# A change to a kernel

A Trainium2 kernel in raw Bass. Each change is traced through the code before it is run; then its result is given, and at the end why.

## The inputs

From the reference program:

~~~python
D_MODEL = 1024
BATCH = 1
SEQ = 1024
DEPTH = 1
DEC_BATCH = 8
DEC_SEQ = 16
PAST_LEN = 256
CHUNK = 64
Q_BLOCK = 128
RET_HEADS = 8
RET_HD = 64
FOX_HEADS = 8
FOX_HD = 64
D_RET = RET_HEADS * RET_HD
D_FOX = FOX_HEADS * FOX_HD
D_MIX = D_RET + D_FOX
IN_COLS = 4 * D_RET + 3 * D_FOX + FOX_HEADS
SPLITS = [D_RET, 2 * D_RET, 3 * D_RET, 4 * D_RET, 4 * D_RET + D_FOX, 4 * D_RET + 2 * D_FOX, 4 * D_RET + 3 * D_FOX]
ROPE_BASE = 10000.0
N_KEYS = 128
N_EXPERTS = N_KEYS * N_KEYS
PEER_HEADS = 8
PEER_DKEY = 256
PEER_HALF = PEER_DKEY // 2
PEER_TOPK = 16
PEER_BLOCK = 128
EPS = 1e-6
kernel_name = 'retention_fox_peer_streaming_step'
F32 = jnp.float32
_drawn_inputs = setup_inputs
def setup_inputs(seed: int = 0) -> dict:
    key = jax.random.key(seed)
    ks = jax.random.split(key, 20)
    nrm = jax.random.normal
    return {
        'x_prompt': nrm(ks[0], (BATCH, SEQ, D_MODEL), F32),
        'x_sample': nrm(ks[1], (DEC_BATCH, DEC_SEQ, D_MODEL), F32),
        'cache_fox_k': nrm(ks[2], (DEPTH, DEC_BATCH, PAST_LEN, FOX_HEADS, FOX_HD), F32),
        'cache_fox_v': nrm(ks[3], (DEPTH, DEC_BATCH, PAST_LEN, FOX_HEADS, FOX_HD), F32),
        'cache_fox_logf': jax.nn.log_sigmoid(2.0 + nrm(ks[4], (DEPTH, DEC_BATCH, PAST_LEN, FOX_HEADS), F32)),
        'state_ret': 0.5 * nrm(ks[5], (DEPTH, DEC_BATCH, RET_HEADS, RET_HD, RET_HD), F32),
        'norm1_g': 1.0 + 0.02 * nrm(ks[6], (DEPTH, D_MODEL), F32),
        'w_in': nrm(ks[7], (DEPTH, D_MODEL, IN_COLS), F32) * (D_MODEL ** -0.5),
        'b_f': 2.0 + 0.5 * nrm(ks[8], (DEPTH, FOX_HEADS), F32),
        'fox_qn_g': 1.0 + 0.02 * nrm(ks[9], (DEPTH, FOX_HEADS, FOX_HD), F32),
        'fox_kn_g': 1.0 + 0.02 * nrm(ks[10], (DEPTH, FOX_HEADS, FOX_HD), F32),
        'ret_out_g': 1.0 + 0.02 * nrm(ks[11], (DEPTH, RET_HEADS, RET_HD), F32),
        'fox_out_g': 1.0 + 0.02 * nrm(ks[12], (DEPTH, FOX_HEADS, FOX_HD), F32),
        'w_out': nrm(ks[13], (DEPTH, D_MIX, D_MODEL), F32) * (D_MIX ** -0.5),
        'norm2_g': 1.0 + 0.02 * nrm(ks[14], (DEPTH, D_MODEL), F32),
        'peer_wq': nrm(ks[15], (DEPTH, D_MODEL, PEER_HEADS * PEER_DKEY), F32) * (D_MODEL ** -0.5),
        'peer_keys': nrm(ks[16], (DEPTH, 2, PEER_HEADS, N_KEYS, PEER_HALF), F32) * (PEER_HALF ** -0.5),
        'peer_u': nrm(ks[17], (DEPTH, N_EXPERTS, D_MODEL), F32) * (D_MODEL ** -0.5),
        'peer_v': nrm(ks[18], (DEPTH, N_EXPERTS, D_MODEL), F32) * (PEER_HEADS ** -0.5),
    }
def setup_inputs(seed=0):
    import zlib
    import numpy as np
    out = dict(_drawn_inputs(seed))
    spreads = {}
    factors = {'fox_qn_g': 3.387,
     'fox_kn_g': 2.723,
     'ret_out_g': 12.222,
     'fox_out_g': 7.645,
     'norm2_g': 7.889}
    for name, (base, spread) in spreads.items():
        noise = np.random.default_rng([zlib.crc32(name.encode()), seed]).standard_normal(out[name].shape)
        drawn = base * np.exp(spread * noise) if base else spread * noise
        out[name] = __import__('jax').numpy.asarray(drawn.astype(out[name].dtype))
    for name, factor in factors.items():
        out[name] = (out[name] * factor).astype(out[name].dtype)
    return out
~~~

## The kernel

This version passes the check below. Parts that the changes do not touch are left out, as marked.

~~~python
import math
import numpy as np
import concourse.bass as bass
from concourse import mybir
from contextlib import ExitStack
F32 = mybir.dt.float32
BF16 = mybir.dt.bfloat16
U32 = mybir.dt.uint32
I32 = mybir.dt.int32
ALU = mybir.AluOpType
ACT = mybir.ActivationFunctionType
AX = mybir.AxisListType
P = 128
D = 1024
KC = D // P
NP_TOK, NB, NS, PAST = 1024, 8, 16, 256
TILES = (NP_TOK + NB * NS) // P
PT = NP_TOK // P
ST = PT
NH, HD = 8, 64
GW = NH * HD
# ... lines 22 to 24 left out
TOPK, NKEY, PH = 16, 128, 8
GELU_C = 2.0 * math.sqrt(2.0 / math.pi)
def emit(nc, a):
    ctx = ExitStack()
    with ctx:
        def sb(name, shape, dt=F32):
            return ctx.enter_context(nc.sbuf_tensor(name, shape, dt))
        def flat(name, n):
            return sb(name, [P, n])
        Hreg = flat("Hreg", KC * P * TILES)
        Wreg = flat("Wreg", 2 * KC * GW)
        Rreg = flat("Rreg", 4 * TILES * GW)
        mixo = sb("mixo", [P, TILES, 2 * GW])
        Xreg = flat("Xreg", 4384)
# ... lines 39 to 45 left out
        ident = sb("ident", [P, P])
# ... lines 47 to 66 left out
        small = sb("small", [P, 64])
        def bc(ap, shape):
            return ap.to_broadcast(shape)
# ... lines 70 to 81 left out
                def sem(name):
                    used.append(nc.alloc_semaphore(f"{name}_{len(phases)}"))
                    return used[-1]
# ... lines 85 to 180 left out
        RQ, RK, RV, RG, FQ, FK, FV = range(7)
        def projection(groups):
            def body(block, sem, ps):
# ... lines 184 to 296 left out
                def _(act):
# ... lines 298 to 314 left out
                    for n, (g, t) in enumerate(steps):
# ... lines 316 to 326 left out
                        if g == RG:
# ... lines 328 to 334 left out
                            nc.scalar.activation(tmp[:, 2 + m % 2, :], z[n % 3][:, :], ACT.Exp,
                                                 scale=-1.0).then_inc(gate_exp, 1)
# ... lines 337 to 347 left out
                def _(pool):
                    steps_done = 0
                    for m, n in enumerate(normed):
# ... lines 351 to 357 left out
                        ins = nc.gpsimd.tensor_tensor(small[:, 32 + o:40 + o], small[:, 16 + o:24 + o],
# ... lines 359 to 367 left out
                def _(dve):
                    count = [0]
                    def link(ins):
                        count[0] += 1
                        ins.then_inc(link_sem, 1)
                        dve.wait_ge(link_sem, count[0])
# ... lines 374 to 382 left out
                    for n, (g, t) in enumerate(steps):
                        zn = z[n % 3][:, :]
                        kind = 0 if t < PT else 1
                        if g in (RQ, RK):
# ... lines 387 to 402 left out
                            if g == RQ:
                                if m >= 2:
                                    dve.wait_ge(tr_done, m - 1)
                                dst = tmp[:, 6 + m % 2, :]
                            else:
                                dst = kn[:, t, :]
# ... lines 409 to 412 left out
                        if g in (RG, FQ, FK):
# ... lines 414 to 430 left out
                            else:
# ... lines 432 to 437 left out
                                if g == FQ:
                                    if mt >= 2:
                                        dve.wait_ge(tr_done, mt - 1)
                                    dst = tmp[:, 6 + mt % 2, :]
                                else:
                                    dst = kn[:, t, :]
# ... lines 444 to 446 left out
        def phase_retention(block, sem, ps):
# ... lines 448 to 466 left out
            def _(sp):
# ... lines 468 to 482 left out
            def _(pe):
# ... lines 484 to 544 left out
            def _(dve):
                count = [0]
                def link(ins):
                    count[0] += 1
                    ins.then_inc(link_sem, 1)
                    dve.wait_ge(link_sem, count[0])
# ... lines 551 to 587 left out
            def _(act):
# ... lines 589 to 599 left out
        def phase_fox(block, sem, ps):
# ... lines 601 to 641 left out
            def _(sp):
# ... lines 643 to 659 left out
            def _(pe):
                def decay_rows(m):
                    h, half = m // 2, m % 2
# ... lines 663 to 785 left out
            def _(act):
                def rows(m):
                    act.wait_ge(cb_mm, m + 1)
                    h, half = m // 2, m % 2
# ... lines 790 to 795 left out
                for n in range(NSTEP + 2):
# ... lines 797 to 803 left out
                    if n < NSTEP:
# ... lines 805 to 808 left out
                        nc.scalar.activation(pr[:, n % 2, 0:w], sN[:, n % 2, 0:w], ACT.Exp, bias=mn[:, n % 4, 0:1],
                                             scale=-1.0, accum_out=mn[:, n % 4, 1:2]).then_inc(exp_done, 1)
# ... lines 811 to 817 left out
                def sample_exp(b):
# ... lines 819 to 821 left out
                    nc.scalar.activation(pn, S2[b % 2], ACT.Exp, bias=mn[:, 0, 0:1], scale=-1.0,
                                         accum_out=mn[:, 0, 1:2]).then_inc(sexp, 1)
# ... lines 824 to 838 left out
            def _(pool):
# ... lines 840 to 842 left out
            def _(dve):
# ... lines 844 to 847 left out
                nc.vector.tensor_tensor_scan(out=cs, data0=ones[0:64, 0:272], data1=lfs,
                                             initial=0.0, op0=ALU.mult, op1=ALU.add).then_inc(cs_done, 1)
# ... lines 850 to 856 left out
                def finish_outputs(r, half):
                    dve.wait_ge(otr_mm, 2 * r + half + 1)
                    dve.wait_ge(rl_done, PT * (2 * r + 2))
                    c = GW + 2 * r * HD
                    nc.vector.tensor_tensor(
# ... lines 862 to 864 left out
                        ALU.mult).then_inc(ofin, 1)
                for n in range(NSTEP + 3):
                    if n < NSTEP:
# ... lines 868 to 873 left out
                        nc.vector.tensor_tensor_reduce(out=sN[:, n % 2, 0:w], in0=sp_[n % 2][:, 0:w],
                                                       in1=cB[:, h % 2, 0:w], scale=1.0, scalar=3e38,
                                                       op0=ALU.add, op1=ALU.min,
                                                       accum_out=mn[:, n % 4, 0:1]).then_inc(ttr_done, 1)
# ... lines 878 to 900 left out
                def sample_softmax(b):
# ... lines 902 to 904 left out
                    nc.vector.reciprocal(mn[:, 0, 2:3], mn[:, 0, 1:2]).then_inc(srl, 1)
# ... lines 906 to 908 left out
                    nc.vector.tensor_scalar(pns, pn, mn[:, 0, 2:3], None, ALU.mult).then_inc(spn, 1)
# ... lines 910 to 919 left out
        wout = Wreg[:, :].rearrange("p (k c) -> p k c", k=KC)
        NSEG = 2 * PH
# ... lines 922 to 943 stand in the diff
            fidx = Xreg[:, X0 + 512:X0 + 768].rearrange("p (s n) -> p s n", s=NSEG)
            cval = Xreg[:, X0 + 768:X0 + 896].rearrange("p (h n) -> p h n", h=PH)
            ci = Xreg[:, X0 + 896:X0 + 1024].bitcast(U32).rearrange("p (h n) -> p h n", h=PH)
            cia = Xreg[:, X0 + 1024:X0 + 1152].bitcast(U32)
            cif = Xreg[:, X0 + 1152:X0 + 1408].rearrange("p (a n) -> p a n", a=2)
            idxf = cif[:, 0, :]
            sel = Xreg[:, X0 + 1408:X0 + 1664].rearrange("p (a n) -> p a n", a=2)
# ... lines 951 to 960 stand in the diff
            yp = ps("yp", [P, D])
# ... lines 962 to 966 left out
            xn = [mixo[:, t, :] for t in range(TILES)]
# ... lines 968 to 970 left out
            w_in, x_in, wq_in = [sem(f"w_in{k}") for k in range(KC)], [sem("x_in0"), sem("x_in1")], sem("wq_in")
            sq_done, ss_done, rs_done, mix_done = sem("sq_done"), sem("ss_done"), sem("rs_done"), sem("mix_done")
            t_mm, ev_a, ev_v, y_mm, x1_done = sem("t_mm"), sem("ev_a"), sem("ev_v"), sem("y_mm"), sem("x1_done")
# ... lines 974 to 995 stand in the diff
                    sp.dma_start(wout[:, k, :], a["w_out"][0, k * P:(k + 1) * P, :]).then_inc(w_in[k], 16)
                for t in range(2):
                    sp.dma_start(xt[t], a["x_prompt"][0, t * P:(t + 1) * P, :]).then_inc(x_in[t], 16)
                sp.dma_start(grow[:, :], a["norm2_g"].partition_broadcast(P)
                             .rearrange("p a c -> p (a c)")).then_inc(g2_in, 16)
# ... lines 1001 to 1006 stand in the diff
                    sp.wait_ge(xn_done, t + 1)
                    sp.dma_start(a["xn"][t], xn[t]).then_inc(xn_out[t % 2], 16)
                    if t + 2 < TILES:
                        sp.wait_ge(x1_out[t % 2], 16 * (t // 2 + 1))
                        src = a["x_prompt"][0, (t + 2) * P:(t + 3) * P, :] if t + 2 < PT else \
                            a["x_sample"].rearrange("b t d -> (b t) d")
                        sp.dma_start(xt[t % 2], src).then_inc(x_in[t % 2], 16)
# ... lines 1014 to 1030 stand in the diff
                            a["y_prompt"][0, (t - 1) * P:t * P, :]
                        sp.dma_start(dst, xb).then_inc(out_done, 16)
                        sp.wait_ge(out_done, 16 * t)
                        if t < TILES:
# ... lines 1035 to 1063 stand in the diff
                        rsqrt(small[:, 60:61], small[:, 58:59], small[:, 56:57], 1.0 / D, nhalf[:, 0:1], xrs)
                    for m in (2 * t, 2 * t + 1):
                        if m < TILES:
                            o = 8 * (m % 2)
                            pool.wait_ge(ss_done, m + 1)
                            rsqrt(small[:, 32 + o:40 + o], small[:, 16 + o:24 + o], small[:, o:o + 8], 1.0 / HD,
                                  nhalf[:, :], rs_done)
# ... lines 1071 to 1086 stand in the diff
                    act.wait_ge(R["xt_mm"], t + 1)
                    nc.scalar.copy(xT[:, 0:4, :], tp[:, 0:4, :])
                    nc.scalar.copy(xT[:, 4:8, :], tp[:, 4:8, :]).then_inc(R["xt_ev"], 1)
                def copy_q(t, b):
                    act.wait_ge(R["q_mm"], 4 * t + b + 1)
                    nc.scalar.copy(qsb[:, b % 2, :], qflat[b % 2]).then_inc(R["q_cp"], 1)
                def evacuate_q(t, b):
                    act.wait_ge(R["qt_mm"], 4 * t + b + 1)
                    nc.scalar.copy(qTs[:, 4 * b:4 * b + 4, :], spp[b % 2][:, :, :]).then_inc(R["q_ev"], 1)
                def move_q(t, part):
                    for f, b in QUERY_STEPS[part]:
                        (copy_q if f == "q" else evacuate_q)(t, b)
                def evacuate_s(t, b):
                    act.wait_ge(R["s_mm"], 4 * t + b + 1)
                    nc.scalar.copy(sc[:, 4 * b:4 * b + 4, :], spp[b][:, :, :]).then_inc(R["s_ev"], 1)
# ... lines 1102 to 1125 stand in the diff
                        act.wait_ge(xrs, t)
                    nc.scalar.activation(xn[t], xt[t % 2], ACT.Square, accum_out=small[:, 56:57]).then_inc(xsq, 1)
                for t in range(TILES + 2):
                    if 1 <= t <= TILES:
                        act.wait_ge(t_mm, t)
                        nc.scalar.copy(mT[t - 1][:, 0:4, :], tp[:, 0:4, :]).then_inc(ev_a, 1)
# ... lines 1132 to 1142 left out
                    for m in (2 * t, 2 * t + 1):
                        if m < TILES:
# ... lines 1145 to 1174 stand in the diff
                    for k in range(KC):
                        last = nc.tensor.transpose(tp[:, k, :], src[:, k * P:(k + 1) * P], ident[:, :])
                    last.then_inc(R["xt_mm"], 1)
                def query(t, b):
                    if b == 0:
                        pe.wait_ge(R["xt_ev"], t + 1)
                    if b >= 2:
                        pe.wait_ge(R["q_cp"], 4 * t + b - 1)
                    elif t >= 1:
                        pe.wait_ge(R["s_ev"], 4 * t)
                    for k in range(KC):
                        last = nc.tensor.matmul(qflat[b % 2], xT[:, k, :], wq[:, k, 512 * b:512 * b + 512],
                                                start=(k == 0), stop=(k == KC - 1))
                    last.then_inc(R["q_mm"], 1)
                def turn_q(t, b):
                    pe.wait_ge(R["q_cp"], 4 * t + b + 1)
                    if b >= 2:
                        pe.wait_ge(R["q_ev"], 4 * t + b - 1)
                    for i in range(4):
                        last = nc.tensor.transpose(spp[b % 2][:, i, :], qsb[:, b % 2, i * P:(i + 1) * P], ident[:, :])
                    last.then_inc(R["qt_mm"], 1)
                def queries(t, part):
                    for f, b in QUERY_STEPS[part]:
                        (query if f == "q" else turn_q)(t, b)
                def key_scores(t):
                    pe.wait_ge(R["q_ev"], 4 * t + 4)
                    for b in range(4):
                        for i in range(4):
                            s = 4 * b + i
# ... lines 1204 to 1229 stand in the diff
                        pe.wait_ge(ev_a, t)
                        pe.wait_ge(ev_v, t)
# ... lines 1232 to 1235 left out
                for t in range(TILES):
                    pe.wait_ge(ev_a, t + 1)
                    pe.wait_ge(ev_v, t + 1)
                    if t == ROUTE0:
                        pe.wait_ge(xn_done, 1)
                        turn_x(0, xn[0])
                        pe.wait_ge(R["xt_ev"], 1)
                    if t + 1 < TILES:
                        turn_mix(t + 1)
                    if t == ROUTE0 + 1:
                        pe.wait_ge(wq_in, 16 * (KC + 1))
# ... lines 1247 to 1250 left out
                        pe.wait_ge(R["s_ev"], 4)
                    if t >= 2:
                        pe.wait_ge(x1_done, t - 1)
                    for c in range(2):
                        for k in range(KC):
                            if t == 0 and c == 0:
                                pe.wait_ge(w_in[k], 16)
                            last = nc.tensor.matmul(oy[t % 2][c], mT[t][:, k, :], wout[:, k, 512 * c:512 * c + 512],
# ... lines 1259 to 1317 stand in the diff
                def rlink(ins):
                    rcount[0] += 1
                    ins.then_inc(R["rlink"], 1)
                    dve.wait_ge(R["rlink"], rcount[0])
                def route(t):
                    cand2 = sc2.rearrange("p (h a) n -> p h (a n)", a=2)
                    dve.wait_ge(R["s_ev"], 4 * t + 4)
# ... lines 1325 to 1375 left out
                    for h in range(PH):
                        last = nc.vector.max_index(ci[:, h, 8:16], cval[:, h, 8:16], cand2[:, h, :])
                        if h in (2, 5):
                            yield
# ... lines 1380 to 1385 stand in the diff
                    rlink(nc.vector.tensor_scalar(cia, cflat, 15, None, ALU.bitwise_and))
                    rlink(nc.vector.tensor_copy(cif[:, 1, :], cia))
# ... lines 1388 to 1391 left out
                    for half in range(2):
# ... lines 1393 to 1395 left out
                        rlink(nc.vector.tensor_tensor(oh4, oh4, bc(f4[:, :, half, :].unsqueeze(2),
                                                                   [P, PH, TOPK, TOPK]), ALU.mult))
# ... lines 1398 to 1417 stand in the diff
                    o = 8 * (t % 2)
                    dve.wait_ge(sq_done, t + 1)
                    nc.vector.tensor_reduce(small[:, o:o + 8], heads(sq), AX.X, ALU.add).then_inc(ss_done, 1)
                    dve.wait_ge(rs_done, t + 1)
                    nc.vector.tensor_tensor(heads(mixo[:, t, GW:]), heads(mixo[:, t, GW:]),
                                            bc(small[:, 32 + o:40 + o].unsqueeze(2), [P, NH, HD]),
                                            ALU.mult).then_inc(vlink, 1)
                    dve.wait_ge(vlink, t + 1)
                    nc.vector.tensor_tensor(mixo[:, t, GW:], mixo[:, t, GW:], gain_fox[:, :],
                                            ALU.mult).then_inc(mix_done, 1)
                first = route(0)
                for t in range(TILES + 2):
                    if 1 <= t <= TILES:
                        dve.wait_ge(t_mm, t)
                        nc.vector.tensor_copy(mT[t - 1][:, 4:8, :], tp[:, 4:8, :]).then_inc(ev_v, 1)
                    if t >= 2:
# ... lines 1434 to 1443 left out
                        nc.vector.scalar_tensor_tensor(out=xn[m], in0=xt[m % 2], scalar=small[:, 60:61],
                                                       in1=grow[:, :], op0=ALU.mult, op1=ALU.mult).then_inc(xn_done, 1)
# ... lines 1446 to 1450 left out
                            next(first, None)
                dve.wait_ge(xn_done, TILES)
# ... lines 1453 to 1474 stand in the diff
        program(phase_retention)
        program(projection([RG, FQ, FK, FV]))
# ... lines 1477 to 1479 left out
def shape_constants():
# ... lines 1481 to 1508 left out
    return {
        "c_ident": np.eye(P, dtype=f),
        "c_causal": causal.astype(f), "c_masks": np.concatenate([maskq, maskn], axis=1).astype(f),
         "c_cos": np.cos(ang).astype(f),
        "c_nsin": (-np.sin(ang)).astype(f), "c_psin": np.sin(ang).astype(f),
# ... lines 1514 to 1523 stand in the diff
         ("new_fox_k_s", (1, NB, NS, NH, HD)), ("new_fox_v_s", (1, NB, NS, NH, HD)),
         ("new_fox_logf_s", (1, NB, NS, NH)), ("new_state_ret_s", (1, NB, NH, HD, HD))]
def kernel(**inputs):
# ... lines 1527 to 1529 left out
    data = {n: np.ascontiguousarray(inputs[n]) for n in _DIRECT}
    data["cache_lf_t"] = np.ascontiguousarray(
        np.asarray(inputs["cache_fox_logf"])[0].transpose(0, 2, 1).reshape(NB * NH, PAST))
    data["keys_t"] = np.ascontiguousarray(
# ... lines 1534 to 1539 stand in the diff
        arrays[f"in_{name}"] = v
        a[name] = nc.dram_tensor(f"in_{name}", v.shape, mybir.dt.from_np(v.dtype), kind="ExternalInput").ap()
    for name, shape in _OUTS:
        a[name] = nc.dram_tensor(f"out_{name}", shape, F32, kind="ExternalOutput").ap()
    a["xn"] = nc.dram_tensor("xn_scratch", (TILES, P, D), F32, kind="Internal").ap()
    a["x1"] = nc.dram_tensor("x1_scratch", (TILES, P, D), F32, kind="Internal").ap()
# ... lines 1546 to 1548 left out
~~~

## The check

Each version is built for the chip and then run in the instruction-level simulator with its race detector on. The run must end, and the outputs must be finite and agree with the reference within bounds. A version can fail by a data race, a semaphore race, a deadlock, NaN or inf, wrong values, a read of memory that it has not written, or a refusal by the build. The simulator fills memory that was never written with NaN and refuses most reads of bytes that still belong to an earlier tile.

## Change 1, to the kernel above

~~~diff
--- before.py
+++ after.py
@@ -922,22 +922,18 @@
         wq = Rreg[:, 0:KC * 2048].rearrange("p (k c) -> p k c", k=KC)
         keysT = Rreg[:, 16384:18432].rearrange("p (s n) -> p s n", s=NSEG)
         def phase_peer(block, sem, ps):
-            NU = NV = 8
-            VQ = NV // 4
-            NW = 16
-            xcur = [Hreg[:, i * D:(i + 1) * D] for i in range(2)]
-            xb = Hreg[:, 3 * D:4 * D]
-            idxV = Hreg[:, 2 * D:2 * D + 3 * P].bitcast(I32).rearrange("p (a n) -> p a n", a=3)
-            wT = Hreg[:, 2 * D + 3 * P:2 * D + 4 * P]
+            NR = 8
+            xrep = Hreg[:, 0:4 * D].rearrange("p (j d) -> p j d", j=4)
             xT = Hreg[:, 4096:5120].rearrange("p (k n) -> p k n", k=KC)
             qTs = Hreg[:, 5120:7168].rearrange("p (s n) -> p s n", s=NSEG)
             sc = Hreg[:, 7168:9216].rearrange("p (s n) -> p s n", s=NSEG)
             sc2 = qTs
             mflat = mixo[:, :, :].rearrange("p t c -> p (t c)")
-            vb = mflat[:, 0:NV * D].rearrange("p (s d) -> p s d", s=NV)
-            ub = Wreg[:, 0:NU * D].rearrange("p (s d) -> p s d", s=NU)
-            idxU = Xreg[:, 0:2 * P].bitcast(I32)
-            gate2 = Xreg[:, 2 * P:4 * P]
+            xb = mflat[:, 8 * D:9 * D]
+            ring = [Wreg[:, 2 * i * D:2 * (i + 1) * D] for i in range(4)] + [mflat[:, 2 * i * D:2 * (i + 1) * D]
+                                                                             for i in range(4)]
+            idxH = Xreg[:, 0:2 * P].bitcast(I32).rearrange("p (a k j) -> p a k j", a=2, j=4)
+            gateH = Xreg[:, 2 * P:4 * P].rearrange("p (a k j) -> p a k j", a=2, j=4)
             X0 = 4 * P
             vals = Xreg[:, X0:X0 + 256].rearrange("p (s n) -> p s n", s=NSEG)
             idx = Xreg[:, X0 + 256:X0 + 512].bitcast(U32).rearrange("p (s n) -> p s n", s=NSEG)
@@ -951,10 +947,13 @@
             ef = Xreg[:, X0 + 1664:X0 + 1792].rearrange("p (h n) -> p h n", h=PH)
             ssum = Xreg[:, X0 + 1792:X0 + 1808]
             cand = Xreg[:, X0 + 1808:X0 + 3856].rearrange("p (h n) -> p h n", h=PH)
-            wz = sb("wz", [P, 32 * NW + 32])
+            xns = cand.rearrange("p h n -> p (h n)")[:, 1024:2048]
+            strips = sb("strips", [P, 2, 4, 32])
             dots = sb("dots", [P, 2, P])
             diag = sb("diag", [P, 4, P])
-            g1, g2, gx, gw = (diag[:, i, :] for i in range(4))
+            gel = sb("gel", [P, 2, 4, 4])
+            gate = sb("gate", [P, P])
+            e32 = sb("e32", [P, 32])
             tp = ps("btp", [P, 8, P])
             qp = [ps(f"qp{i}", [P, 4, P]) for i in range(2)]
             spp = [ps(f"spp{i}", [P, 4, P]) for i in range(2)] + qp
@@ -974,22 +973,17 @@
             pstep, vlink, g2_in = sem("pstep"), sem("vlink"), sem("g2_in")
             xsq, xrs, xn_done = sem("xsq"), sem("xrs"), sem("xn_done")
             x1_out, xn_out = [sem("x1_out0"), sem("x1_out1")], [sem("xn_out0"), sem("xn_out1")]
-            u_in = [sem(f"u_in{i}") for i in range(NU)]
-            v_in = [sem(f"v_in{i}") for i in range(VQ)]
-            u_used, v_used, wz_zero, wz_set = sem("u_used"), sem("v_used"), sem("wz_zero"), sem("wz_set")
-            gel1, gel2, gw_done, elink = (sem(x) for x in ("gel1", "gel2", "gw_done", "elink"))
-            wt_mm, wt_ev, it_mm, iv_done, iu_done = (sem(x) for x in ("wt_mm", "wt_ev", "it_mm", "iv_done", "iu_done"))
+            uv_in = [sem(f"uv_in{i}") for i in range(NR)]
+            dot_done, uv_free, strip_done = sem("dot_done"), sem("uv_free"), sem("strip_done")
+            gel1, gel2, elink = sem("gel1"), sem("gel2"), sem("elink")
+            e32_in, sel_done, gate_done, moved = sem("e32_in"), sem("sel_done"), sem("gate_done"), sem("moved")
+            g_moved, xr_in = sem("g_moved"), sem("xr_in")
             y_out, xb_in, out_done = sem("y_out"), sem("xb_in"), sem("out_done")
             names = ("xn_in", "xt_mm", "xt_ev", "q_mm", "q_cp", "qt_mm", "q_ev", "s_mm", "s_ev",
                      "csub", "gexp", "rlink")
             R = {n: sem("r_" + n) for n in names}
             ROUTE0 = 2
-            RLINKS, ELINKS = 22, 6
-            u_tab, v_tab = a["peer_u"][0], a["peer_v"][0]
-            def by_slot(ap):
-                return ap.rearrange("p (c j) -> p j c", j=4)
-            def by_token(ap):
-                return ap.rearrange("p (j c) -> p j c", j=4)
+            uv_tab = a["peer_uv"]
             @block.sync
             def _(sp):
                 for k in range(KC):
@@ -1001,6 +995,7 @@
                 for k in range(KC):
                     sp.dma_start(wq[:, k, :], a["peer_wq"][0, k * P:(k + 1) * P, :]).then_inc(wq_in, 16)
                 sp.dma_start(keysT, a["keys_t"]).then_inc(wq_in, 16)
+                sp.dma_start(e32[:, :], a["c_e32"]).then_inc(e32_in, 16)
                 for t in range(TILES):
                     sp.wait_ge(x1_done, t + 1)
                     sp.dma_start(a["x1"][t], xt[t % 2]).then_inc(x1_out[t % 2], 16)
@@ -1014,17 +1009,20 @@
                     if t == 0:
                         sp.wait_ge(xn_out[0], 16)
                         sp.wait_ge(x1_out[0], 16)
-                        sp.dma_start(xcur[0], a["xn"][0]).then_inc(R["xn_in"], 16)
-                        sp.dma_start(xb, a["x1"][0]).then_inc(xb_in, 16)
                 for i in range(2):
                     sp.wait_ge(xn_out[i], 16 * (5 - i))
                     sp.wait_ge(x1_out[i], 16 * (5 - i))
+                sp.dma_start(xb, a["x1"][0]).then_inc(xb_in, 16)
                 for t in range(TILES + 1):
+                    if t < TILES:
+                        if t >= 1:
+                            sp.wait_ge(dot_done, t * P)
+                        for b in range(4):
+                            sp.dma_start(xrep[32 * b:32 * b + 32], a["xn"][t].rearrange("(j i) d -> i j d", j=4)
+                                         ).then_inc(xr_in, 16)
                     if t + 1 < TILES:
-                        if t >= 1:
-                            sp.wait_ge(u_used, t * P)
-                            sp.wait_ge(R["xt_mm"], t)
-                        sp.dma_start(xcur[(t + 1) % 2], a["xn"][t + 1]).then_inc(R["xn_in"], 16)
+                        sp.wait_ge(sel_done, t + 1)
+                        sp.dma_start(xns, a["xn"][t + 1]).then_inc(R["xn_in"], 16)
                     if t >= 1:
                         sp.wait_ge(y_out, t)
                         dst = a["y_sample"].rearrange("b t d -> (b t) d") if t - 1 == ST else \
@@ -1035,29 +1033,20 @@
                             sp.dma_start(xb, a["x1"][t]).then_inc(xb_in, 16)
             @block.gpsimd
             def _(pool):
-                def gather_u(t, s):
+                def gather(t, s):
                     n = t * P + s
-                    if n >= NU:
-                        pool.wait_ge(u_used, n - NU + 1)
+                    if n >= NR and n % 4 == 0:
+                        pool.wait_ge(uv_free, n // 4 - 1)
                     nc.gpsimd.indirect_dma_start(
-                        ub[:, n % NU, :], None, u_tab,
-                        bass.IndirectOffsetOnAxis(ap=idxU[:, (t % 2) * P + s:(t % 2) * P + s + 1], axis=0)
-                    ).then_inc(u_in[n % NU], 16)
-                def gather_v(t, s):
-                    n = t * P + s
-                    if n >= NV and n % 4 == 0:
-                        pool.wait_ge(v_used, n // 4 - VQ + 1)
-                    nc.gpsimd.indirect_dma_start(
-                        vb[:, n % NV, :], None, v_tab,
-                        bass.IndirectOffsetOnAxis(ap=idxV[:, t % 3, s:s + 1], axis=0)
-                    ).then_inc(v_in[n // 4 % VQ], 16)
+                        ring[n % NR], None, uv_tab,
+                        bass.IndirectOffsetOnAxis(ap=idxH[:, t % 2, s // 4, s % 4:s % 4 + 1], axis=0)
+                    ).then_inc(uv_in[n % NR], 16)
                 steps_done = [0]
                 def rsqrt(out, tmp, ssq, scale, half, done):
                     nc.gpsimd.tensor_scalar(tmp, ssq, scale, EPS, ALU.mult, ALU.add).then_inc(pstep, 1)
                     steps_done[0] += 1
                     pool.wait_ge(pstep, steps_done[0])
                     nc.gpsimd.tensor_tensor(out, tmp, half, ALU.pow).then_inc(done, 1)
-                nc.gpsimd.memset(wz[:, :], 0.0).then_inc(wz_zero, 1)
                 for t in range(TILES + 2):
                     if t >= 2:
                         pool.wait_ge(xsq, t - 1)
@@ -1071,16 +1060,10 @@
                 pool.wait_ge(y_mm, TILES)
                 for i in range(2):
                     pool.wait_ge(xn_out[i], 16 * (5 - i))
-                for t in range(TILES + 1):
-                    if t < TILES:
-                        pool.wait_ge(iu_done, t + 1)
-                    if t >= 1:
-                        pool.wait_ge(iv_done, t)
+                for t in range(TILES):
+                    pool.wait_ge(moved, 16 * (t + 1))
                     for s in range(P):
-                        if t < TILES:
-                            gather_u(t, s)
-                        if t >= 1:
-                            gather_v(t - 1, s)
+                        gather(t, s)
             @block.scalar
             def _(act):
                 def evacuate_x(t):
@@ -1102,24 +1085,16 @@
                 def gate_exp(t):
                     act.wait_ge(R["csub"], t + 1)
                     nc.scalar.activation(ef, ef, ACT.Exp).then_inc(R["gexp"], 1)
-                def turned_numbers(t):
-                    act.wait_ge(it_mm, t + 1)
-                    nc.scalar.copy(by_slot(idxV[:, t % 3, :]), by_token(tp[:, 0, :])).then_inc(iv_done, 1)
-                def gelu_exp(t):
-                    act.wait_ge(gel1, t + 1)
-                    nc.scalar.activation(g2, g1, ACT.Exp, scale=-1.0).then_inc(gel2, 1)
-                def turned_weights(t):
-                    act.wait_ge(wt_mm, t + 1)
-                    if t >= 1:
-                        act.wait_ge(wz_set, 16 * t)
-                    nc.scalar.copy(by_slot(wT), by_token(tp[:, 4, :])).then_inc(wt_ev, 1)
-                    act.wait_ge(wt_ev, t + 1)
-                def set_weights(t, k):
-                    n = 16 * t + k
-                    if n >= 2:
-                        act.wait_ge(v_used, 2 * n - 2)
-                    o = 31 + 32 * 8 * (k % 2)
-                    nc.scalar.copy(wz[:, o:o + 32 * 8:32], wT[:, 8 * k:8 * k + 8]).then_inc(wz_set, 1)
+                def move_blocks(t, done, src, dst, sem_moved):
+                    act.wait_ge(done, t + 1)
+                    for b in range(4):
+                        for j in range(4):
+                            nc.scalar.copy(dst[32 * b:32 * b + 32, t % 2, :, j],
+                                           src[32 * j:32 * j + 32, 32 * b:32 * b + 32]).then_inc(sem_moved, 1)
+                def gelu_tanh(t, k):
+                    n = 32 * t + k
+                    act.wait_ge(gel1, n + 1)
+                    nc.scalar.activation(gel[:, n % 2, 2, :], gel[:, n % 2, 1, :], ACT.Tanh).then_inc(gel2, 1)
                 def square(t):
                     act.wait_ge(x1_done, t + 1)
                     if t >= 1:
@@ -1145,30 +1120,26 @@
                             if m >= 1:
                                 act.wait_ge(ss_done, m)
                             nc.scalar.activation(sq, mixo[:, m, GW:], ACT.Square).then_inc(sq_done, 1)
-                act.wait_ge(x1_out[1], 16 * 4)
-                turned_numbers(0)
-                act.wait_ge(wz_zero, 1)
-                for t in range(TILES + 1):
-                    for s in range(P):
+                move_blocks(0, sel_done, idxf, idxH, moved)
+                move_blocks(0, gate_done, gate, gateH, g_moved)
+                for t in range(TILES):
+                    for k in range(32):
                         if t < TILES - 1:
-                            if s == 6:
+                            if k == 1:
                                 evacuate_x(t + 1)
-                            elif s == 22:
+                            elif k == 5:
                                 move_q(t + 1, 0)
-                            elif s == 38:
+                            elif k == 9:
                                 move_q(t + 1, 1)
-                            elif s == 54:
+                            elif k == 13:
                                 for b in range(4):
                                     evacuate_s(t + 1, b)
-                            elif s == 126:
+                            elif k == 31:
                                 gate_exp(t + 1)
-                        if t >= 1 and s % 8 == 0:
-                            set_weights(t - 1, s // 8)
+                        gelu_tanh(t, k)
                     if t < TILES - 1:
-                        turned_numbers(t + 1)
-                    if t < TILES:
-                        gelu_exp(t)
-                        turned_weights(t)
+                        move_blocks(t + 1, sel_done, idxf, idxH, moved)
+                        move_blocks(t + 1, gate_done, gate, gateH, g_moved)
             @block.tensor
             def _(pe):
                 def turn_x(t, src):
@@ -1204,26 +1175,18 @@
                             last = nc.tensor.matmul(spp[b][:, i, :], qTs[:, s, :], keysT[:, s, :],
                                                     start=True, stop=True)
                         last.then_inc(R["s_mm"], 1)
-                def turn_numbers(t):
-                    pe.wait_ge(iu_done, t + 1)
-                    nc.tensor.transpose(tp[:, 0, :], idxf, ident[:, :]).then_inc(it_mm, 1)
-                def turn_weights(t):
-                    pe.wait_ge(gw_done, t + 1)
-                    nc.tensor.transpose(tp[:, 4, :], gw, ident[:, :]).then_inc(wt_mm, 1)
-                def add_v(t, q):
-                    n = 32 * t + q
-                    if q == 0 and t >= 1:
+                def add_v(t, k):
+                    n = 32 * t + k
+                    if k == 0 and t >= 1:
                         pe.wait_ge(y_out, t)
-                    pe.wait_ge(v_in[n % VQ], 64 * (n // VQ + 1))
-                    if q % 2 == 0:
-                        pe.wait_ge(wz_set, 16 * t + q // 2 + 1)
+                    pe.wait_ge(strip_done, n + 1)
                     for c in range(2):
                         for j in range(4):
-                            o = 31 - q + 32 * ((4 * q + j) % NW)
-                            last = nc.tensor.matmul(yp[32 * j:32 * j + 32, 512 * c:512 * c + 512], wz[:, o:o + 32],
-                                                    vb[:, (4 * n + j) % NV, 512 * c:512 * c + 512],
-                                                    start=(q == 0), stop=(q == 31))
-                    last.then_inc(v_used, 1)
+                            last = nc.tensor.matmul(yp[32 * j:32 * j + 32, 512 * c:512 * c + 512],
+                                                    strips[:, n % 2, j, :],
+                                                    ring[(4 * n + j) % NR][:, D + 512 * c:D + 512 * c + 512],
+                                                    start=(k == 0), stop=(k == 31))
+                    last.then_inc(uv_free, 1)
                 def turn_mix(t):
                     pe.wait_ge(mix_done, t + 1)
                     if t >= 1:
@@ -1259,59 +1222,55 @@
                                                     start=(k == 0), stop=(k == KC - 1))
                     last.then_inc(y_mm, 1)
                 pe.wait_ge(x1_done, TILES)
-                turn_numbers(0)
-                for t in range(TILES + 1):
-                    for s in range(P):
+                for t in range(TILES):
+                    for k in range(32):
                         if t < TILES - 1:
-                            if s == 4:
-                                pe.wait_ge(R["xn_in"], 16 * t + 32)
-                                pe.wait_ge(iv_done, t + 1)
-                                if t >= 1:
-                                    pe.wait_ge(wt_ev, t)
-                                turn_x(t + 1, xcur[(t + 1) % 2])
-                            elif s == 20:
+                            if k == 1:
+                                pe.wait_ge(R["xn_in"], 16 * t + 16)
+                                turn_x(t + 1, xns)
+                            elif k == 5:
                                 queries(t + 1, 0)
-                            elif s == 36:
+                            elif k == 9:
                                 queries(t + 1, 1)
-                            elif s == 52:
+                            elif k == 13:
                                 key_scores(t + 1)
-                        if t >= 1 and s % 4 == 3:
-                            add_v(t - 1, s // 4)
-                    if t < TILES - 1:
-                        turn_numbers(t + 1)
-                    if t < TILES:
-                        turn_weights(t)
+                        add_v(t, k)
             @block.vector
             def _(dve):
                 def dot(t, s):
                     n = t * P + s
-                    dve.wait_ge(u_in[n % NU], 16 * (n // NU) + 16)
-                    nc.vector.scalar_tensor_tensor(out=ub[:, n % NU, :], in0=ub[:, n % NU, :], scalar=1.0,
-                                                   in1=xcur[t % 2], op0=ALU.mult, op1=ALU.mult,
-                                                   accum_out=dots[:, t % 2, s:s + 1]).then_inc(u_used, 1)
+                    dve.wait_ge(uv_in[n % NR], 16 * (n // NR) + 16)
+                    row = ring[n % NR][:, 0:D]
+                    nc.vector.scalar_tensor_tensor(out=row, in0=row, scalar=1.0, in1=xrep[:, s % 4, :],
+                                                   op0=ALU.mult, op1=ALU.mult,
+                                                   accum_out=dots[:, t % 2, s:s + 1]).then_inc(dot_done, 1)
                 links = [0]
                 def link(ins):
                     links[0] += 1
                     ins.then_inc(elink, 1)
                     dve.wait_ge(elink, links[0])
-                def gelu_in(t):
-                    x = dots[:, t % 2, :]
-                    dve.wait_ge(u_used, (t + 1) * P)
-                    link(nc.vector.scalar_tensor_tensor(out=g1, in0=x, scalar=GELU_C * 0.044715, in1=x,
+                def weigh(t, k):
+                    n = 32 * t + k
+                    x = dots[:, t % 2, 4 * k:4 * k + 4]
+                    g = gel[:, n % 2]
+                    dve.wait_ge(dot_done, 4 * n + 4)
+                    link(nc.vector.scalar_tensor_tensor(out=g[:, 0, :], in0=x, scalar=0.5 * GELU_C * 0.044715, in1=x,
                                                         op0=ALU.mult, op1=ALU.mult))
-                    link(nc.vector.scalar_tensor_tensor(out=g1, in0=g1, scalar=GELU_C, in1=x,
+                    nc.vector.scalar_tensor_tensor(out=g[:, 1, :], in0=g[:, 0, :], scalar=0.5 * GELU_C, in1=x,
+                                                   op0=ALU.add, op1=ALU.mult).then_inc(gel1, 1)
+                    if k == 0:
+                        dve.wait_ge(g_moved, 16 * (t + 1))
+                    nc.vector.scalar_tensor_tensor(out=g[:, 3, :], in0=x, scalar=0.5, in1=gateH[:, t % 2, k, :],
+                                                   op0=ALU.mult, op1=ALU.mult)
+                    dve.wait_ge(gel2, n + 1)
+                    link(nc.vector.scalar_tensor_tensor(out=g[:, 0, :], in0=g[:, 2, :], scalar=1.0, in1=g[:, 3, :],
                                                         op0=ALU.add, op1=ALU.mult))
-                    nc.vector.tensor_scalar_max(g1, g1, -80.0).then_inc(gel1, 1)
-                    link(nc.vector.tensor_tensor(gx, x, gate2[:, (t % 2) * P:(t % 2) * P + P], ALU.mult))
-                def gelu_out(t):
-                    dve.wait_ge(gel2, t + 1)
-                    link(nc.vector.tensor_scalar_add(g1, g2, 1.0))
-                    link(nc.vector.reciprocal(g2, g1))
-                    if t >= 1:
-                        dve.wait_ge(wt_mm, t)
-                    nc.vector.tensor_tensor(gw, g2, gx, ALU.mult).then_inc(gw_done, 1)
+                    if n >= 2:
+                        dve.wait_ge(uv_free, n - 1)
+                    nc.vector.tensor_tensor(strips[:, n % 2], bc(e32[:, :].unsqueeze(1), [P, 4, 32]),
+                                            bc(g[:, 0, :].unsqueeze(2), [P, 4, 32]), ALU.mult).then_inc(strip_done, 1)
                 def finish(t):
-                    dve.wait_ge(v_used, 32 * (t + 1))
+                    dve.wait_ge(uv_free, 32 * (t + 1))
                     dve.wait_ge(xb_in, 16 * t + 16)
                     nc.vector.tensor_tensor(xb, yp[:, :], xb, ALU.add).then_inc(y_out, 1)
                 rcount = [0]
@@ -1380,6 +1339,8 @@
                     rlink(last)
                     yield
                     cflat = ci.rearrange("p h n -> p (h n)")
+                    if t >= 1:
+                        dve.wait_ge(moved, 16 * t)
                     rlink(nc.vector.tensor_scalar(cia, cflat, 4, None, ALU.logical_shift_right))
                     rlink(nc.vector.tensor_copy(cif[:, 0, :], cia))
                     yield
@@ -1398,20 +1359,19 @@
                         yield
                         rlink(nc.vector.tensor_reduce(sel[:, half, :], oh, AX.X, ALU.add))
                         yield
-                    if t >= 1:
-                        dve.wait_ge(it_mm, t)
-                    rlink(nc.vector.scalar_tensor_tensor(out=idxf, in0=sel[:, 0, :], scalar=float(NKEY),
-                                                         in1=sel[:, 1, :], op0=ALU.mult, op1=ALU.add))
-                    nc.vector.tensor_copy(idxU[:, (t % 2) * P:(t % 2) * P + P], idxf).then_inc(iu_done, 1)
+                    nc.vector.scalar_tensor_tensor(out=idxf, in0=sel[:, 0, :], scalar=float(NKEY),
+                                                   in1=sel[:, 1, :], op0=ALU.mult, op1=ALU.add).then_inc(sel_done, 1)
                     nc.vector.tensor_tensor(ef, cval, bc(cval[:, :, 0:1], [P, PH, TOPK]), ALU.subtract
                                             ).then_inc(R["csub"], 1)
                     yield
                     dve.wait_ge(R["gexp"], t + 1)
                     rlink(nc.vector.tensor_reduce(ssum[:, 0:8], ef, AX.X, ALU.add))
                     rlink(nc.vector.reciprocal(small[:, 48:56], ssum[:, 0:8]))
-                    rlink(nc.vector.tensor_tensor(
-                        gate2[:, (t % 2) * P:(t % 2) * P + P].rearrange("p (h n) -> p h n", h=PH),
-                        ef, bc(small[:, 48:56].unsqueeze(2), [P, PH, TOPK]), ALU.mult))
+                    if t >= 1:
+                        dve.wait_ge(g_moved, 16 * t)
+                    nc.vector.tensor_tensor(gate[:, :].rearrange("p (h n) -> p h n", h=PH), ef,
+                                            bc(small[:, 48:56].unsqueeze(2), [P, PH, TOPK]),
+                                            ALU.mult).then_inc(gate_done, 1)
                 def heads(ap):
                     return ap.rearrange("p (h d) -> p h d", h=NH)
                 def normalise(t):
@@ -1453,22 +1413,20 @@
                 dve.wait_ge(x1_out[0], 16 * 5)
                 for _ in first:
                     pass
+                dve.wait_ge(e32_in, 16)
                 for t in range(TILES):
-                    dve.wait_ge(R["xn_in"], 16 * t + 16)
+                    dve.wait_ge(xr_in, 64 * (t + 1))
                     coming = route(t + 1) if t + 1 < TILES else iter(())
                     for s in range(P):
                         dot(t, s)
-                        if s == 1 and t >= 1:
-                            gelu_out(t - 1)
-                        if s == 4 and t >= 2:
-                            finish(t - 2)
+                        if s % 4 == 3:
+                            weigh(t, s // 4)
+                        if s == 4 and t >= 1:
+                            finish(t - 1)
                         if s >= 68:
                             next(coming, None)
                     for _ in coming:
                         pass
-                    gelu_in(t)
-                gelu_out(TILES - 1)
-                finish(TILES - 2)
                 finish(TILES - 1)
         program(phase_norm)
         program(projection([RQ, RK, RV]))
@@ -1514,10 +1472,11 @@
         "c_dec": np.ascontiguousarray(dec.transpose(2, 0, 1, 3)).astype(f), "c_sdec": sdec.astype(f),
         "c_bind": (n[:, None] // NS == np.arange(NB)[None, :]).astype(f),
         "c_iota": np.broadcast_to(np.arange(TOPK, dtype=f), (P, TOPK)).copy(),
+        "c_e32": (n[:, None] % 32 == np.arange(32)[None, :]).astype(f),
         "c_e8": e8.astype(f), "c_e64": e64.astype(f),
     }
 _DIRECT = ["x_prompt", "x_sample", "cache_fox_k", "cache_fox_v", "state_ret", "norm1_g", "w_in", "b_f", "fox_qn_g",
-           "fox_kn_g", "ret_out_g", "fox_out_g", "w_out", "norm2_g", "peer_wq", "peer_u", "peer_v"]
+           "fox_kn_g", "ret_out_g", "fox_out_g", "w_out", "norm2_g", "peer_wq"]
 _OUTS = [("y_prompt", (1, NP_TOK, D)), ("y_sample", (NB, NS, D)),
          ("new_fox_k_p", (1, 1, NP_TOK, NH, HD)), ("new_fox_v_p", (1, 1, NP_TOK, NH, HD)),
          ("new_fox_logf_p", (1, 1, NP_TOK, NH)), ("new_state_ret_p", (1, 1, NH, HD, HD)),
@@ -1534,6 +1493,7 @@
         np.asarray(inputs["peer_keys"])[0].transpose(3, 1, 0, 2).reshape(P, 2 * PH, NKEY))
     data["c_wff"] = np.ascontiguousarray(
         np.asarray(inputs["w_in"])[0, :, 7 * GW:].reshape(KC, P, NH).transpose(1, 0, 2))
+    data["peer_uv"] = np.concatenate([np.asarray(inputs["peer_u"])[0], np.asarray(inputs["peer_v"])[0]], axis=1)
     data.update(shape_constants())
     arrays, a = {}, {}
     for name, v in data.items():
~~~

### Trace

1. The diff, hunk by hunk.
 - Buffers: `xcur`, `idxV`, `wT`, `vb`, `ub`, `idxU`, `gate2` go. `xrep` = Hreg 0:4096, `xb` = mflat 8192:9216, an 8-slot `ring` of 2048 floats, and `idxH`/`gateH` = Xreg 0:512 come in.
 - `xns` lies in the upper half of `cand`. `wz` becomes `strips`; `gel`, `gate`, `e32` are new.
 - Semaphores: `uv_in[8]`, `dot_done`, `uv_free`, `strip_done`, `sel_done`, `gate_done`, `moved`, `g_moved`, `xr_in`, `e32_in`.
 - sync: loads `e32`, four `xrep` DMAs and one `xns` DMA per tile; the `xb` load moves later.
 - gpsimd: one gather of joined u|v rows; the `wz` memset goes.
 - scalar: `move_blocks` and `gelu_tanh`.
 - tensor: `add_v` uses `strips` and `ring`; the two extra transposes go.
 - vector: `dot`, `weigh`, `finish`, the route guards and the main loop.
 - Host: `c_e32` and `peer_uv`.

2. Layout. `dst[32b.., t%2, :, j] = src[32j.., 32b:32b+32]`, so partition 32b+i at (k, j) holds token 32j+i, slot 32b+k. `xrep[32b+i, j]` is token 32j+i from `"(j i) d -> i j d"`. Gather s=4k+j reads `idxH[:, t%2, k, j]` and `dot` uses `xrep[:, s % 4]`; these match. With e32[p,m] = (p%32==m), the matmul sums the four blocks b into `yp[32j+m]`. Over k=0..31 that covers all 128 slots.

3. PSUM. `yp` is 4096 bytes per partition, two banks. Each (j, c) pair is its own quadrant × bank, with `start=(k == 0)` once. The Trainium skill's PSUM page makes the has_written clear per bank × quadrant, so no group clears another's bits.

4. Bounds and space. Wreg is 2·8·512 = 8192 floats, four slots; mflat is 9216, four slots plus `xb` at 8192:9216. `xns` ends at 512+1808+2048 = 4368, below 4384. New tensors are strips 1024 + gel 128 + gate 512 + e32 128 = 1792 bytes, against 2176 freed by `wz`. It fits.

5. Can a gather overwrite a live row? For n=8 the wait is `uv_free` ≥ 1, which releases group 0; for n=12, ≥ 2; for n=1148, ≥ 286, and it reuses group 285. `uv_free` follows `strip_done`, which follows `dot_done` ≥ 4n+4, so the u half is finished too. `uv_in[n%8]` is waited at 16·(n//8)+16 with only one gather in flight per slot. The PE reads the v half behind `strip_done`, which follows those waits.

6. Initial reuse. The ring over Wreg waits `y_mm` = 9. Over mixo it waits `xn_out` 80 and 64. `xb` overwrites xn[8] after the same `xn_out` waits on sync. `xrep` follows the x1_out and xn_out waits. The removed ACT wait on `x1_out[1]` guarded `idxV` in Hreg, and ACT no longer writes there.

7. `xns` against `cand`. The load for xn[t+1] waits `sel_done` ≥ t+1, after route(t)'s candidate work. `turn_x(t+1, xns)` waits `xn_in` ≥ 16t+16, and increments are one per t: 16 at t=0, 128 at t=7. route(t+1) starts only after `s_ev` ≥ 4t+8, downstream of that transpose. Ordered.

8. `tp` after the removed `iv_done` and `wt_ev` waits: the remaining reader is `evacuate_x(t)`, and `query(t, 0)` waits `xt_ev` ≥ t+1 before the next turn. For t=0, ev_a and ev_v reach 9 in the earlier loop.

9. Index and gate buffers. `idxf` is rewritten after `moved` ≥ 16t and `gate` after `g_moved` ≥ 16t. `idxH[(t+1)%2]` is overwritten after gelu_tanh(t,31), by which time tile t-1's gathers have all been consumed.

10. `xrep`, `xb` and `yp`. SP waits `dot_done` ≥ 128t before reloading `xrep`; DVE waits `xr_in` ≥ 64(t+1). `finish(t-1)` at s=4 needs `uv_free` 32t and `xb_in` 16t. `add_v(t,0)` needs `y_out` t. At t=1, weigh(1,0) at s=3 needs only `uv_free` ≥ 31, so no cycle arises there.

11. A cycle through `gate_exp`? ACT runs it at k=31, between gelu_tanh(30) and gelu_tanh(31). DVE's weigh(31) at s=127 needs the latter, so `csub` must be issued by s=126. The `gexp` wait must also not run before weigh(30) at s=123. From s=68, that requires 54 to 58 yields before `csub`. The yields in 1325 to 1375 and some later ones are left out, so this stays open.

12. `weigh`, line by line at t=0, k=0, n=0. `dot_done` ≥ 4 covers `x`. The first op writes g[0] with `link`, so it has completed. The second writes g[1] and increments `gel1`. Then, after `g_moved` ≥ 16:
 `nc.vector.scalar_tensor_tensor(out=g[:, 3, :], in0=x, ...)` has no `then_inc` and no link.
 The next lines are `dve.wait_ge(gel2, n + 1)` and `link(...(out=g[:, 0, :], in0=g[:, 2, :], scalar=1.0, in1=g[:, 3, :] ...))`.

13. Does the `gel2` wait order the g[3] write? `gel2` is raised by ACT's Tanh, which waits only `gel1` ≥ 1, raised by the g[1] op in front of the g[3] op. ACT may finish Tanh while the g[3] op is in flight. Nothing downstream of the g[3] write feeds `gel2`. A sequencer wait is no completion signal for it.

14. Does DVE order alone suffice? The VectorE page of the Trainium skill says the drain does not make a same-engine read-after-write safe: with no semaphore between two consecutive DVE ops, measured reads were stale. The g[3] op and its reader are consecutive datapath ops, and the rows are only four elements long. The removed `gelu_in` linked its counterpart: `link(nc.vector.tensor_tensor(gx, ...))`. Every other dependent pair here is linked or counted: g[0] twice, `dots` by `dot_done`, `strips` by `strip_done`. The g[3] pair is the one left open.

15. Remaining places. The second write of g[0] against its read by the g[1] op is ordered through gel1 → gel2. `strips[:, n%2]` reuse waits `uv_free` ≥ n-1. `e32` is waited at 16. 0.5·x·gate·(1+tanh(0.5·GELU_C·(x+0.044715x³))) is the tanh GELU, since GELU_C carries the factor 2. Values agree.

16. Weighing. The unordered write and read of `gel[:, n % 2, 3, :]` is present on every schedule and arises at the first `weigh`, tile 0. The possible gate cycle rests on unseen yields and would arise only near s=123 to 127 of that tile. The forecast is a data race on g[3].

Verdict before the run: it fails with a data race (chance of passing: 7 in 100).

### Result

The version failed with a data race.

~~~text
RaceCondition: Single-core race (core 0)
READ(gel) without proper synchronization with prior op WRITE(gel) which is DVE instruction #833, but this READ is only synchronized with DVE instructions through #832.
Prior Instruction I-14740 : DVE TensorScalarPtr wait:S[g_moved_6]>=16 out=[dt.float32@gel_set+12:[[32, 128], [1, 4]]] in=[dt.float32@dots_set:[[256, 128], [1, 4]], 0.5, dt.float32@Xreg_set+256:[[4384, 128], [1, 4]]] op0=AluOpType.mult reverse0=False op1=AluOpType.mult reverse1=False apply_transpose=False is_tensor_scalar_addr=False is_scalar_tensor_tensor=True is_tensor_tensor_scan=False negate_second_output=False 
Current Instruction I-14742 : DVE TensorScalarPtr wait:S[gel2_6]>=1 out=[dt.float32@gel_set:[[32, 128], [1, 4]]] in=[dt.float32@gel_set+8:[[32, 128], [1, 4]], 1, dt.float32@gel_set+12:[[32, 128], [1, 4]]] op0=AluOpType.add reverse0=False op1=AluOpType.mult reverse1=False apply_transpose=False is_tensor_scalar_addr=False is_scalar_tensor_tensor=True is_tensor_tensor_scan=False negate_second_output=False  update:S[elink_6]++1
~~~

## Trying a fix

Steps 12 to 14 found this fault. The prior I-14740, which waits `g_moved` >= 16, writes g[3] at `gel` +12 as DVE #833. The current I-14742 waits `gel2` >= 1 and reads those bytes, synchronized only through #832. A `link` on the write supplies the missing completion wait.

~~~diff
--- before.py
+++ after.py
@@ -1261,6 +1261,6 @@
                     if k == 0:
                         dve.wait_ge(g_moved, 16 * (t + 1))
-                    nc.vector.scalar_tensor_tensor(out=g[:, 3, :], in0=x, scalar=0.5, in1=gateH[:, t % 2, k, :],
-                                                   op0=ALU.mult, op1=ALU.mult)
+                    link(nc.vector.scalar_tensor_tensor(out=g[:, 3, :], in0=x, scalar=0.5, in1=gateH[:, t % 2, k, :],
+                                                        op0=ALU.mult, op1=ALU.mult))
                     dve.wait_ge(gel2, n + 1)
                     link(nc.vector.scalar_tensor_tensor(out=g[:, 0, :], in0=g[:, 2, :], scalar=1.0, in1=g[:, 3, :],
~~~

`link` raises `elink` when the g[3] write completes and holds DVE until then, so the following read is ordered. Its Python counter keeps the later `elink` targets correct, and the wait depends on no other engine, so it adds no cycle and no space. The remaining risk is the `gate_exp` timing of step 11, which rests on left-out yields, or another race hidden by the first. The other printed pairs are linked or counted. Chance of passing: 88 in 100.

The patched version deadlocked.

~~~text
DeadlockException: Deadlock detected!
simulate(): machine quiescent with 54 timeline(s) still parked — deadlock:
  core 0 I-11501: parked on DeviceAcquire { device: Engine { engine: PE, component: WAIT_STAGE }, role: OTHER, parts: DeviceParts { mask: 65535, mode: 0 } }
  core 0 I-11501: parked on SemWait { wait: SyncWait { sync_type: semaphore, id: 178, ant_name: Some("strip_done_6"), wait_mode: sem_ge_imm, wait_value: Some(30), wait_reg: None }, receive_overhead_ns: 29 }
  core 0 I-11502: parked on DeviceAcquire { device: Engine { engine: PE, component: WAIT_STAGE }, role: OTHER, parts: DeviceParts { mask: 65535, mode: 0 } }
  core 0 I-11503: parked on DeviceAcquire { device: Engine { engine: PE, component: WAIT_STAGE }, role: OTHER, parts: DeviceParts { mask: 65535, mode: 0 } }
[cut]
~~~

### A second try, on top of the first

The first try cured the race, and the cycle of step 11, which it hid, now shows. PE I-11501 waits `strip_done_6` >= 30, for `weigh(0, 29)`, which DVE calls at s=119. The rest is cut, so the parked DVE wait is inferred: likely `gexp` in `route(1)`, reached at s 115 to 118, after strip 29. ACT then waits in `gelu_tanh(0, 29)` for `gel1` >= 30, while the change put `gate_exp(1)` at k=31. For a `gate_exp` at k=K, the `gexp` wait must fall at s >= 4K-1, after `weigh(K-1)`, and the call that issues `csub`, one yield earlier, at s <= 4K+2. K=29 admits `gexp` waits at s 115 to 119, the whole likely window. Moving this ACT call leaves the DVE schedule alone.

~~~diff
--- before.py
+++ after.py
@@ -1135,5 +1135,5 @@
                                 for b in range(4):
                                     evacuate_s(t + 1, b)
-                            elif k == 31:
+                            elif k == 29:
                                 gate_exp(t + 1)
                         gelu_tanh(t, k)
~~~

At k=29 ACT has finished `gelu_tanh(t, 28)` and waits only `csub`, which DVE issues before `weigh(t, 29)`. The `gexp` wait then ends and both engines go on. Buffers, counts and waits stay the same, and `ef` keeps its `csub` and `gexp` order. The risk is that the inferred DVE wait is wrong, that the left-out yields differ between tiles, or that a later tile holds another fault. Chance of passing: 85 in 100.

The patched version passed the check.

The run confirms that both patches together pass the simulator; the patched version was not run on a chip. `link` cures the race. Moving `gate_exp` to k=29 removes the stall and gives up no part of the change, though ACT now waits for `csub` before Tanh 29 and 30 as well. That DVE was parked on `gexp` at s 115 to 118 rests on left-out yields; the pass supports it but does not show it.

## Why change 1 failed

The race turns on the point of the Trainium skill's VectorE page that the drain after every DVE op is no visibility fence: a same-engine read-after-write on DVE with no explicit drain between needs a semaphore. Before the change, `link` on the write of `gx` supplied it. The page measured stale reads between consecutive DVE ops on trn2, so a chip is exposed too: a stale g[3] would enter the expert weights. How often this four-element pair would go stale is not run.

The second fault is a circular wait. Two in-order engines that wait on each other must meet both waits in a compatible order. Before the change `gate_exp` was ACT's only round trip with DVE inside the slot loop: `gelu_exp(t)` came after it, and `set_weights` waited on `v_used`, raised by TensorE. ACT could therefore reach `gate_exp` at s=126 while DVE was parked on `gexp`. The change put a Tanh round trip into every group of four slots, so the place of `gate_exp` among them became part of correctness.

The trace in hindsight. Steps 12 to 14 decided the race. For the circular wait, step 11 gave the right two conditions and left them open for want of the yields.

Step 16 placed a possible cycle "only near s=123 to 127". That does not hold: `strip_done` never reached 30, so DVE had stopped by `weigh(0, 29)` at s=119. The race report had come first and ended the run before that point of tile 0, so it could not show the second fault. The pass of the patched version settles for the simulator that the order with `gate_exp` at k=29 runs through every tile.

To carry over. When a batched computation becomes a short chain of VectorE ops with a ScalarE step inside, trace each operand's last writer to the semaphore its reader waits on. A round trip that starts at an earlier op does not cover a VectorE write issued after that op. Then check every other wait between the two engines against the new round trips: neither engine may come to a wait that the other answers only after a wait of its own, unless the first engine has already issued what that wait needs.
